# A change to a kernel

A Trainium2 kernel in raw Bass. Each change is traced through the code before it is run; then its result is given, and at the end why.

## The inputs

From the reference program:

~~~python
D_MODEL = 1024
BATCH = 1
SEQ = 1024
DEPTH = 1
DEC_BATCH = 8
DEC_SEQ = 8
PAST_LEN = 2048
PAGE_SIZE = 128
HEAD_DIM = 64
MLA_HEADS = 8
MLA_Q_RANK = 256
MLA_KV_RANK = 128
MLA_NOPE = 64
MLA_ROPE = 32
MLA_V = 64
DIL_HEADS = 8
DIL_PAIRS = ((128, 1), (512, 4), (2048, 16))
MAX_WINDOW = 2048
D_MIX = MLA_HEADS * MLA_V + DIL_HEADS * HEAD_DIM
IN_COLS = MLA_Q_RANK + MLA_KV_RANK + MLA_ROPE + 3 * DIL_HEADS * HEAD_DIM
D_FF = 2816
CONV_W = 3
ROPE_THETA = 10000.0
EPS = 1e-6
Q_BLOCK = 128
NEG = -1e30
MLA_SCALE = (MLA_NOPE + MLA_ROPE) ** -0.5
DIL_SCALE = HEAD_DIM ** -0.5
kernel_name = "hymba_mla_dilated_swa_convffn_step"
_drawn_inputs = setup_inputs
def setup_inputs(seed: int = 0) -> dict:
    key = jax.random.key(seed)
    ks = jax.random.split(key, 32)
    f32 = jnp.float32
    def nrm(k, shape, scale):
        return jax.random.normal(k, shape, f32) * scale
    def gain(k, shape):
        return 1.0 + 0.05 * jax.random.normal(k, shape, f32)
    n_pages = PAST_LEN // PAGE_SIZE
    n_pool = (DEC_BATCH * n_pages * 5) // 4
    w_buf = min(MAX_WINDOW, PAST_LEN)
    page_table = jax.random.permutation(ks[0], n_pool)[:DEC_BATCH * n_pages].reshape(DEC_BATCH, n_pages).astype(jnp.int32)
    return {
        "x_prompt": nrm(ks[1], (BATCH, SEQ, D_MODEL), 1.0),
        "x_sample": nrm(ks[2], (DEC_BATCH, DEC_SEQ, D_MODEL), 1.0),
        "cache_kv_latent": nrm(ks[3], (DEPTH, n_pool, PAGE_SIZE, MLA_KV_RANK), 1.0),
        "cache_k_rope": nrm(ks[4], (DEPTH, n_pool, PAGE_SIZE, MLA_ROPE), 1.0),
        "state_win_k": nrm(ks[5], (DEPTH, DEC_BATCH, w_buf, DIL_HEADS, HEAD_DIM), 1.0),
        "state_win_v": nrm(ks[6], (DEPTH, DEC_BATCH, w_buf, DIL_HEADS, HEAD_DIM), 1.0),
        "state_ffn_conv": nrm(ks[7], (DEPTH, DEC_BATCH, CONV_W - 1, D_FF), 1.0),
        "page_table": page_table,
        "g_attn": gain(ks[8], (DEPTH, D_MODEL)),
        "w_in": nrm(ks[9], (DEPTH, D_MODEL, IN_COLS), D_MODEL ** -0.5),
        "g_q_a": gain(ks[10], (DEPTH, MLA_Q_RANK)),
        "w_q_b": nrm(ks[11], (DEPTH, MLA_Q_RANK, MLA_HEADS * (MLA_NOPE + MLA_ROPE)), MLA_Q_RANK ** -0.5),
        "g_kv_a": gain(ks[12], (DEPTH, MLA_KV_RANK)),
        "w_uk": nrm(ks[13], (DEPTH, MLA_KV_RANK, MLA_HEADS * MLA_NOPE), MLA_KV_RANK ** -0.5),
        "w_uv": nrm(ks[14], (DEPTH, MLA_KV_RANK, MLA_HEADS * MLA_V), MLA_KV_RANK ** -0.5),
        "w_out": nrm(ks[15], (DEPTH, D_MIX, D_MODEL), D_MIX ** -0.5),
        "g_ffn": gain(ks[16], (DEPTH, D_MODEL)),
        "w_gate": nrm(ks[17], (DEPTH, D_MODEL, D_FF), D_MODEL ** -0.5),
        "w_up": nrm(ks[18], (DEPTH, D_MODEL, D_FF), D_MODEL ** -0.5),
        "conv_w": nrm(ks[19], (DEPTH, CONV_W, D_FF), CONV_W ** -0.5),
        "conv_b": nrm(ks[20], (DEPTH, D_FF), 0.01),
        "w_down": nrm(ks[21], (DEPTH, D_FF, D_MODEL), D_FF ** -0.5),
        "g_final": gain(ks[22], (D_MODEL,)),
    }
def setup_inputs(seed=0):
    import zlib
    import numpy as np
    out = dict(_drawn_inputs(seed))
    spreads = {}
    factors = {'cache_k_rope': 3.695, 'g_q_a': 8.0, 'conv_b': 8.0}
    for name, (base, spread) in spreads.items():
        noise = np.random.default_rng([zlib.crc32(name.encode()), seed]).standard_normal(out[name].shape)
        drawn = base * np.exp(spread * noise) if base else spread * noise
        out[name] = __import__('jax').numpy.asarray(drawn.astype(out[name].dtype))
    for name, factor in factors.items():
        out[name] = (out[name] * factor).astype(out[name].dtype)
    return out
~~~

## The kernel

This version passes the check below. Parts that the changes do not touch are left out, as marked.

~~~python
import concourse.bass as bass
from concourse import mybir
from contextlib import ExitStack
import numpy as np
F32 = mybir.dt.float32
F32R = mybir.dt.float32r
I32 = mybir.dt.int32
ALU = mybir.AluOpType
ACT = mybir.ActivationFunctionType
AX = mybir.AxisListType
P = 128
D_MODEL = 1024
SEQ = 1024
DEC_B = 8
DEC_T = 8
# ... lines 16 to 33 left out
PT = SEQ // P
NT = PT + 1
# ... lines 36 to 54 left out
def shape_tables():
# ... lines 56 to 80 left out
    return {
        "rot": rot, "causal": causal, "dilated": dilated, "window": window,
        "fresh": fresh, "own": own, "ident": np.eye(P, dtype=f),
        "fold": np.tile(np.eye(DEC_T, dtype=f), (P // DEC_T, 1)),
# ... lines 85 to 94 left out
    last = False
# ... lines 96 to 107 left out
def staged(eng, prep, main, count=NT, lead=None):
    turns = (count - 2) // 2
    if lead is None:
        prep(Step.of(0))
        prep(Step.of(1))
# ... lines 113 to 115 left out
    with eng.Fori(0, turns) as it:
        for u in range(2):
# ... lines 118 to 120 left out
            prep(ahead)
            main(here)
    for n in range(2 * turns + 1, count):
        here, ahead = Step.of(n), Step.of(n + 1)
        here.last = n == count - 1
        if not here.last:
            ahead.last = n + 1 == count - 1
            prep(ahead)
        main(here)
def project(nc, sem, io):
    ctx = ExitStack()
    with ctx:
# ... lines 133 to 166 left out
        S = {n: sem(n) for n in (
            "p_const wload0 wload1 wload2 wload3 xload0 xload1 rload0 rload1 w_hi w_lo p_half x_ms x_eps x_rs xn_ok xT_ps xT_hi xT_lo "
            "z0_ps z1_ps z2_ps z3_ps c_ms c_eps c_rs cn_ok cT_ps cT_hi cT_lo kr_a kr_ok d_a dq_ok dk_ok dv_ok "
            "q_ps q_nope q_a q_ok kv_ps k_nope k_rope v_ok "
            "o_c o_kr o_dq o_dk o_dv o_q o_k o_v sink").split()}
# ... lines 172 to 195 left out
        def _(sp):
# ... lines 197 to 214 left out
            def store(t, ap, dst, ready, done, count=1):
                sp.wait_ge(S[ready], t.n * count + count)
# ... lines 217 to 258 left out
            for n in "o_dk o_dv".split():
                sp.wait_ge(S[n], 16 * (PT + DEC_B))
            for n in "o_k o_v".split():
                sp.wait_ge(S[n], 16 * PT)
# ... lines 263 to 284 left out
        def _(act):
# ... lines 286 to 296 left out
            def prep(t):
# ... lines 298 to 340 left out
            def lead():
                square(Step.of(0))
                weights(0, 4)
                prep(Step.of(0))
                weights(4, 8)
                square(Step.of(1))
                prep(Step.of(1))
                weights(8, len(loads))
            staged(act, prep, main, lead=lead)
        @block.vector
        def _(dve):
# ... lines 352 to 362 left out
            def prep(t):
# ... lines 364 to 413 left out
            def lead():
                normalize(Step.of(0))
                weights(0, 4)
                prep(Step.of(0))
                weights(4, 8)
                normalize(Step.of(1))
                prep(Step.of(1))
                weights(8, len(loads))
            staged(dve, prep, main, lead=lead)
        @block.tensor
        def _(pe):
            def prep(t):
# ... lines 426 to 476 left out
            staged(pe, prep, main)
class Ring:
    def __init__(self, nc, sem, ps, tag, count):
        self.banks = [ps(f"{tag}_bank{i}", [P, 512]) for i in range(count)]
        self.S = {n: sem(f"{tag}_{n}") for n in ("bank_ps", "bank_hi", "bank_d", "bank_a")}
# ... lines 482 to 497 left out
    def ready(self, eng, e):
        eng.wait_ge(self.S["bank_ps"], self.use[e] + 1)
        return self.bank(e)
# ... lines 501 to 506 left out
class PromptSide:
    def __init__(self, nc, sem, sb, ps, io, kind, ring):
        self.nc, self.io, self.kind, self.ring = nc, io, kind, ring
# ... lines 510 to 514 left out
        self.qn = sb(t("qn"), [P, PT, 2 * self.d])
        self.kn = sb(t("kn"), [P, PT, 2 * self.d])
        self.vn = sb(t("vn"), [P, PT, 2 * HD])
        self.qh, self.kh, self.kl = (sb(t(n), [P, 2, SEQ], F32R) for n in ("qh", "kh", "kl"))
        self.ql = sb(t("ql"), [P, 2, SEQ], F32R) if kind == 0 else None
        self.vh = [sb(t(f"vh{i}"), [P, PT, 2 * HD], F32R) for i in range(2)]
        self.vl = [sb(t(f"vl{i}"), [P, PT, 2 * HD], F32R) for i in range(2)]
        self.ph, self.pl = (sb(t(n), [P, PT, 2, P], F32R) for n in ("ph", "pl"))
# ... lines 523 to 530 left out
        self.S = {n: sem(t(n)) for n in (
            "table q_in0 q_in1 k_in0 k_in1 v_in k_lo k_ok v_hi v_lo neg_go exp recip norm o_ps o_a o_d o_out0 o_out1 sink").split()}
        self.units = [(s + 2) // 2 for s in range(PT)]
        self.STEPS = PAIRS * PT
# ... lines 535 to 539 left out
    def plan(self):
        E = self.events = []
        def prep(n, what, f):
            for h in self.heads():
                E.append((("prep", n, what, h, f), 0.45))
            if self.kind == 1 and what == 1:
                E.append((("swap", n, f), 0))
        def score(k, c, h):
            E.append((("score", k, h, c), (0.18, 0.12)[self.kind] * self.chunks(k % PT)[c][1] / 128))
        E.append((("load_qk", 0), 0))
        E.append((("load_v", 0), 0))
        prep(0, 0, 0)
        prep(0, 1, 0)
        E.append((("split_v", 0), 0))
        for k in range(2):
            for h in range(2):
                score(k, 0, h)
            E.append((("exp", k), 0))
        E.append((("over", 0), 0))
        for k in range(self.STEPS):
            n, s = divmod(k, PT)
            if k:
                E.append((("out", k - 1), 0))
                if s in (0, 4):
                    E.append((("store", (k - 1) // PT, (k - 1) % PT // 4), 0))
            if k + 1 < self.STEPS:
                E.append((("over", k + 1), 0))
            if s == 0:
                if n:
                    pass
                else:
                    prep(0, 0, 1)
                prep(n, 1, 1)
# ... lines 573 to 576 left out
            if s == 5 and more:
                prep(n + 1, 0, 0)
                E.append((("split_v", n + 1), 0))
            if s == 6 and more:
                prep(n + 1, 1, 0)
            todo = []
            if k + 2 < self.STEPS:
                todo = [(c, h) for c in range(len(self.chunks((k + 2) % PT))) for h in range(2)]
            for u in range(self.units[s]):
                E.append((("turn", k, u), 0.11 * 2 * min(2, s + 1 - 2 * u)))
                if u >= 1 and todo and (u >= 3 or todo[0][0] == 0):
                    score(k + 2, *todo.pop(0))
            while todo:
                score(k + 2, *todo.pop(0))
            if k + 2 < self.STEPS:
                E.append((("exp", k + 2), 0))
            if s == 7 and more:
                prep(n + 1, 0, 1)
            E.append((("value", k), 0.36 * (s + 1)))
# ... lines 596 to 598 left out
        for e, _ in E:
            if e[0] == "prep" and e[2] == 1:
# ... lines 601 to 603 left out
    def bank_use(self, e):
        return {"prep": "hd", "score": "d", "turn": "hd"}.get(e[0])
    def sync(self, sp, e):
        S, io, nc = self.S, self.io, self.nc
        what = e[0]
        if what in ("load_qk", "load_v"):
            n = e[1]
            rows = lambda ap: ap.rearrange("(j p) c -> p j c", p=P)
            c = slice(n * 2 * self.d, (n + 1) * 2 * self.d)
            cv = slice(n * 2 * HD, (n + 1) * 2 * HD)
            q, k, v = self.src
            if what == "load_qk":
                if n:
                    self.ring.ready(sp, ("prep", n - 1, 1, self.heads()[-1], 1))
                for f in range(2):
                    j = slice(4 * f, 4 * f + 4)
                    sp.dma_start(self.qn[:, j], rows(q[0:SEQ])[:, j, c]).then_inc(S[f"q_in{f}"], 16)
                    sp.dma_start(self.kn[:, j], rows(k[0:SEQ])[:, j, c]).then_inc(S[f"k_in{f}"], 16)
                    if n == 0 and f == 0:
                        t = io["causal"][:, SEQ - 640:SEQ] if self.kind == 0 else io["dilated"]
                        sp.dma_start(self.table[:], t).then_inc(S["table"], 16)
            else:
                if n:
                    sp.wait_ge(S["v_lo"], n)
                sp.dma_start(self.vn[:], rows(v[0:SEQ])[:, :, cv]).then_inc(S["v_in"], 16)
        elif what == "store":
            n, f = e[1], e[2]
            sp.wait_ge(S["o_a"], n * PT + 4 * f + 4)
            sp.wait_ge(S["o_d"], n * PT + 4 * f + 4)
            sp.dma_start(io["s_o"][self.row0 + n, :, f * 512:(f + 1) * 512], self.ot[:, f * 512:(f + 1) * 512])\
                .then_inc(S[f"o_out{f}"], 16)
    def sync_end(self, sp):
        for f in range(2):
            sp.wait_ge(self.S[f"o_out{f}"], 16 * PAIRS)
    def gpsimd(self, pool, e):
        S, nc = self.S, self.nc
        if e[0] == "over":
            k = e[1]
            s = k % PT
            w = (s + 1) * P
            pool.wait_ge(S["recip"], k + 1)
            for h in range(2):
                p = self.pr[:, k % 2, h, 0:w]
                nc.gpsimd.tensor_scalar(p, p, self.rden[:, k % 2, h:h + 1], 1.0, ALU.mult, ALU.mult)\
                    .then_inc(S["norm"], 1)
        elif e[0] == "split_v":
            n = e[1]
            pool.wait_ge(S["v_in"], 16 * n + 16)
            if n >= 2:
                pool.wait_ge(S["o_ps"], (n - 1) * PT)
            vh, vl = self.vh[n % 2], self.vl[n % 2]
            nc.gpsimd.tensor_scalar(vh[:], self.vn[:], 1.0, 1.0, ALU.mult, ALU.mult).then_inc(S["v_hi"], 1)
            pool.wait_ge(S["v_hi"], n + 1)
            nc.gpsimd.tensor_tensor(vl[:], self.vn[:], vh[:].bitcast(F32), ALU.subtract).then_inc(S["v_lo"], 1)
    def scalar(self, act, e):
        S, R, nc = self.S, self.ring.S, self.nc
        if e[0] == "prep":
# ... lines 661 to 666 stand in the diff
                for j in range(2):
                    src = bank[j * HD:(j + 1) * HD]
                    if what == 1:
                        nc.scalar.copy(self.kl[HD:P, j, cols], src).then_inc(S["sink"], 1)
                    nc.scalar.copy(hi[0:HD, j, cols], src).then_inc((S["sink"], R["bank_hi"])[j], 1)
        elif e[0] == "swap":
            _, n, f = e
            cols = slice(f * 512, f * 512 + 512)
            self.ring.done(act, ("prep", n, 1, 0, f))
            nc.scalar.copy(self.kl[0:HD, :, cols], self.kh[HD:P, :, cols]).then_inc(S["k_ok"], 1)
        elif e[0] == "exp":
            k = e[1]
            s = k % PT
            w, last = (s + 1) * P, len(self.chunks(s)) - 1
            for h in range(2):
                self.ring.done(act, ("score", k, h, last))
                p = self.pr[:, k % 2, h, 0:w]
                nc.scalar.activation(p, p, ACT.Exp, bias=self.nm[:, k % 2, last, h:h + 1], scale=-1.0,
                                     accum_out=self.den[:, k % 2, h:h + 1]).then_inc(S["exp"], 1)
        elif e[0] == "turn":
            _, k, u = e
            m = min(2, k % PT + 1 - 2 * u)
            bank = self.ring.ready(act, e)
            if u == 0 and k:
                act.wait_ge(S["o_ps"], k)
            nc.scalar.copy(self.ph[:, 2 * u:2 * u + m], self.turned(bank, m)).then_inc(R["bank_hi"], 1)
        elif e[0] == "out":
            k = e[1]
            n, s = divmod(k, PT)
            act.wait_ge(S["o_ps"], k + 1)
            if s % 4 == 0 and n:
                act.wait_ge(S[f"o_out{s // 4}"], 16 * n)
            nc.scalar.copy(self.ot[0:HD, s * P:(s + 1) * P], self.o_bank[0:HD, 0, :]).then_inc(S["o_a"], 1)
    def vector(self, dve, e):
        S, R, nc = self.S, self.ring.S, self.nc
        if e[0] == "prep":
            _, n, what, h, f = e
            cols = slice(f * 512, f * 512 + 512)
            hi, lo, bank = (self.qh, self.kh)[what], (self.ql, self.kl)[what], self.ring.hi(dve, e)
            if self.kind == 0:
                nc.vector.tensor_tensor(lo[0:QK, h, cols], bank[0:QK], hi[0:QK, h, cols].bitcast(F32),
                                        ALU.subtract).then_inc(R["bank_d"], 1)
                return
            for j in range(2):
                nc.vector.tensor_tensor(hi[HD:P, j, cols], bank[j * HD:(j + 1) * HD],
                                        hi[0:HD, j, cols].bitcast(F32), ALU.subtract)\
                    .then_inc((S["k_lo"], R["bank_d"])[j], 1)
        elif e[0] == "score":
            _, k, h, c = e
            s = k % PT
            c0, w = self.chunks(s)[c]
            bank = self.ring.ready(dve, e)
            if k < 2:
                dve.wait_ge(S["table"], 16)
            else:
                b = k - 2
                u = min((c0 + w + 2 * P - 1) // (2 * P), self.units[b % PT])
                self.ring.ready(dve, ("turn", b, u - 1))
# ... lines 725 to 729 left out
            if c:
                self.ring.done(dve, ("score", k, h, 0))
# ... lines 732 to 736 left out
        elif e[0] == "over":
            k = e[1]
            dve.wait_ge(S["exp"], 2 * k + 2)
            nc.vector.reciprocal(self.rden[:, k % 2, :], self.den[:, k % 2, :]).then_inc(S["recip"], 1)
        elif e[0] == "turn":
            _, k, u = e
            m = min(2, k % PT + 1 - 2 * u)
            nc.vector.tensor_tensor(self.pl[:, 2 * u:2 * u + m], self.turned(self.ring.hi(dve, e), m),
                                    self.ph[:, 2 * u:2 * u + m].bitcast(F32), ALU.subtract).then_inc(R["bank_d"], 1)
        elif e[0] == "out":
            k = e[1]
            n, s = divmod(k, PT)
# ... lines 749 to 752 left out
    def tensor(self, pe, e):
        S, R, nc = self.S, self.ring.S, self.nc
        if e[0] == "prep":
            _, n, what, h, f = e
            pe.wait_ge(S[("q_in0", "q_in1", "k_in0", "k_in1")[2 * what + f]], 16 * n + 16)
            src, bank = (self.qn, self.kn)[what], self.ring.take(pe, e)
# ... lines 759 to 765 left out
        elif e[0] == "score":
            _, k, h, c = e
            n, s = divmod(k, PT)
# ... lines 769 to 772 left out
            if s % 4 == 0 and h == 0 and c == 0:
                for what in range(2):
                    self.ring.done(pe, ("prep", n, what, self.heads()[-1], s // 4))
                if self.kind == 1:
                    pe.wait_ge(S["k_ok"], self.k_units["prep", n, 1, 0, s // 4])
# ... lines 778 to 784 left out
        elif e[0] == "turn":
# ... lines 786 to 789 left out
            for i in range(min(2, k % PT + 1 - 2 * u)):
# ... lines 791 to 794 left out
        elif e[0] == "value":
            k = e[1]
            n, s = divmod(k, PT)
# ... lines 798 to 803 left out
            for u in range(self.units[s]):
                self.ring.done(pe, ("turn", k, u))
# ... lines 806 to 810 left out
class LatentSide:
    def __init__(self, nc, sem, sb, ps, io, prompt):
        self.nc, self.io = nc, io
        self.ring, self.ident, self.zero, self.zero_in = prompt.ring, prompt.ident, prompt.table, prompt.S["table"]
# ... lines 815 to 831 left out
        self.fold = sb("m_fold", [P, NS])
# ... lines 833 to 844 left out
        self.S = {n: sem("m_" + n) for n in (
            "pages const q_in w_in new_in c_new0 c_new1 c_new2 qn_ok q3_h q3_l w_h w_l rw3_h rw3_l pre_h "
            "r3_h r3_l c_hi cs neg_go turn_go exp recip stored").split()}
# ... lines 848 to 854 left out
    def plan(self):
        B = DEC_B
        E = self.events = []
        early = self.early = [("setup",), ("load", 0, 0), ("load", 0, 1), ("load", 0, 2), ("load", 0, 3), ("pre_uk",), ("pre_qn",), ("pre_qr",), ("pre_new",),
                              ("pre_lat", 0), ("pre_lat", 1), ("rows", 0)]
        early += [("load", 1, i) for i in range(4)]
        for g in range(4 * B + 6):
# ... lines 862 to 866 left out
            if b < B:
                E.append((("cT", g), 0.45))
            if 1 <= g <= 4 * B:
                E.append((("s", g - 1), 0.95))
            if h == 0 and 1 <= b <= B:
                E.append((("exp", b - 1), 0))
# ... lines 873 to 878 left out
            if h == 0 and b < B:
                E.append((("s_new", b), 0.4))
            if h == 1 and 2 <= b <= B + 1:
                E.append((("fold", b - 2), 0.9))
# ... lines 883 to 888 left out
        E.append((("final",), 2.0))
    def bank_use(self, e):
        if e[0] in ("pre_qr", "rT", "o", "final"):
            return "a"
        if e[0] in ("s", "s_new"):
            return "d"
        if e[0] in ("pre_uk", "pre_qn", "pre_new", "pre_lat", "cT", "fold", "p", "p_new"):
# ... lines 896 to 898 left out
    def sync(self, sp, e):
        S, io = self.S, self.io
        if e[0] == "setup":
# ... lines 902 to 907 left out
            for i in range(2):
                sp.dma_start(self.fresh[i * NS:(i + 1) * NS, :], io["fresh"]).then_inc(S["const"], 16)
                sp.dma_start(self.fold[i * NS:(i + 1) * NS, :], io["ident"][0:NS, 0:NS]).then_inc(S["const"], 16)
            sp.wait_ge(S["pages"], 16)
        elif e[0] == "load":
# ... lines 913 to 915 left out
            if b == 2 and h == 0:
# ... lines 917 to 919 left out
                self.ring.ready(sp, ("pre_uk",))
            if b >= 3:
                self.ring.ready(sp, ("cT", 4 * (b - 3) + 3))
# ... lines 923 to 933 left out
        elif e[0] == "final":
# ... lines 935 to 938 left out
    def gpsimd(self, pool, e):
        S, nc = self.S, self.nc
        if e[0] == "rows":
            g = e[1]
            b, h = divmod(g, 4)
            r3, r = self.r3[g % 2], self.r[b % 2][:, 4 * h:4 * h + 4, :]
            pool.wait_ge(S[f"r_in{b % 2}{h}"], 64 * (b // 2) + 64)
            if g >= 2:
                self.ring.ready(pool, ("rT", g - 2))
            nc.gpsimd.tensor_scalar(r3[:, :, 0:ROPE], r, 1.0, 1.0, ALU.mult, ALU.mult).then_inc(S["r3_h"], 1)
            nc.gpsimd.tensor_scalar(r3[:, :, 2 * ROPE:], r, 1.0, 1.0, ALU.mult, ALU.mult).then_inc(S["r3_h"], 1)
            pool.wait_ge(S["r3_h"], 2 * g + 2)
            nc.gpsimd.tensor_tensor(r3[:, :, ROPE:2 * ROPE], r, r3[:, :, 0:ROPE].bitcast(F32), ALU.subtract)\
                .then_inc(S["r3_l"], 1)
        elif e[0] == "c_split":
            _, b, i = e
            if i == 0:
                if b:
                    self.ring.ready(pool, ("o", b - 1))
                else:
                    self.ring.ready(pool, ("pre_lat", 1))
            for h in ((0, 1), (1, 2), (3,))[i]:
                pool.wait_ge(S[f"c_in{b % 3}{h}"], 64 * (b // 3) + 64)
            if i == 2:
                pool.wait_ge(S[f"c_new{b % 3}"], 16 * (b // 3) + 16)
            parts = ([(P, 0, 6)], [(P, 6, 12)], [(P, 12, 16), (DEC_T, 16, 17)])[i]
            for n, j0, j1 in parts:
                c, hl = self.c[b % 3][0:n, j0:j1, :], self.c_hl[0:n, j0:j1, :]
                nc.gpsimd.tensor_scalar(hl[:, :, 0:P], c, 1.0, 1.0, ALU.mult, ALU.mult).then_inc(S["c_hi"], 1)
            pool.wait_ge(S["c_hi"], 4 * b + (1, 2, 4)[i])
            for n, j0, j1 in parts:
                c, hl = self.c[b % 3][0:n, j0:j1, :], self.c_hl[0:n, j0:j1, :]
                last = nc.gpsimd.tensor_tensor(hl[:, :, P:], c, hl[:, :, 0:P].bitcast(F32), ALU.subtract)
                if j1 != PAGES:
                    last.then_inc(S["cs"], 1)
    def scalar(self, act, e):
        S, R, nc = self.S, self.ring.S, self.nc
        k = e[0]
        bank = self.ring.ready(act, e) if self.bank_use(e) in ("a", "hd") else None
        if k == "setup":
            act.wait_ge(S["q_in"], 32)
            nc.scalar.copy(self.qn.rearrange("p (h c) -> p h c", h=HEADS), self.q[:, :, 0:NOPE]).then_inc(S["qn_ok"], 1)
            nc.scalar.copy(self.q3[:, :, 0:ROPE], self.q[:, :, NOPE:]).then_inc(S["q3_h"], 1)
            nc.scalar.copy(self.q3[:, :, ROPE:2 * ROPE], self.q[:, :, NOPE:]).then_inc(S["q3_h"], 1)
            act.wait_ge(S["new_in"], 32)
            nc.scalar.copy(self.rw3[:, 0:ROPE], self.rw[:]).then_inc(S["rw3_h"], 1)
            nc.scalar.copy(self.rw3[:, 2 * ROPE:], self.rw[:]).then_inc(S["rw3_h"], 1)
            act.wait_ge(S["w_in"], 16)
            nc.scalar.copy(self.wuv_h[:], self.wuv).then_inc(S["w_h"], 1)
        elif k == "pre_uk":
            nc.scalar.copy(self.ukT_h, bank[:].rearrange("p (i n) -> p i n", i=PAIRS)).then_inc(R["bank_hi"], 1)
        elif k == "pre_qn":
            nc.scalar.copy(self.qnT_h, bank[:, 0:PAIRS * NS].rearrange("p (i n) -> p i n", i=PAIRS)).then_inc(R["bank_hi"], 1)
        elif k == "pre_qr":
            nc.scalar.copy(self.q_r[:].rearrange("p b (h t) -> p b h t", h=HEADS),
                           bank[0:3 * ROPE].rearrange("p (h b t) -> p b h t", h=HEADS, b=DEC_B)).then_inc(R["bank_a"], 1)
        elif k == "pre_new":
            nc.scalar.copy(self.rwT[:], bank[0:3 * ROPE, P:P + NS]).then_inc(S["pre_h"], 1)
            nc.scalar.copy(self.cwT_h[:], bank[:, 0:NS]).then_inc(R["bank_hi"], 1)
        elif k == "pre_lat":
            i = e[1]
# ... lines 1000 to 1008 stand in the diff
            self.ring.done(act, ("s", 4 * b + 3))
            p = self.pr[self.half(b), :]
            nc.scalar.activation(p, p, ACT.Exp, bias=self.st[self.half(b), 4:5], scale=-1.0,
                                 accum_out=self.st[self.half(b), 6:7]).then_inc(S["exp"], 1)
        elif k == "p":
            _, b, i = e
            if b:
                self.ring.ready(act, ("o", b - 1))
            nc.scalar.copy(self.pT[:, 8 * i:8 * i + 8, 0:NS], bank[:].rearrange("p (j n) -> p j n", j=8))\
                .then_inc(R["bank_hi"], 1)
        elif k == "p_new":
            nc.scalar.copy(self.pT[0:DEC_T, PAGES, 0:NS], bank[0:DEC_T, 0:NS]).then_inc(R["bank_hi"], 1)
        elif k == "o":
            b = e[1]
            act.wait_ge(S["recip"], 2 * b + 2)
            if b:
                self.ring.ready(act, ("fold", b - 1))
            nc.scalar.activation(self.oe[:], bank[:, 0:2 * P], ACT.Copy, scale=self.st[:, 7:8]).then_inc(R["bank_a"], 1)
        elif k == "fold":
            b = e[1]
            nc.scalar.copy(self.ol_h[:, :, b * DEC_T:(b + 1) * DEC_T],
                           bank[:, 0:NS].rearrange("p (h t) -> p h t", h=HEADS)).then_inc(R["bank_hi"], 1)
        elif k == "final":
            o = bank[:].rearrange("p (i e n) -> p i e n", i=PAIRS, e=2)
            nc.scalar.copy(self.oT[0:HD], o[0:HD, :, 0]).then_inc(S["pre_h"], 1)
            nc.scalar.copy(self.oT[HD:P], o[HD:P, :, 1]).then_inc(R["bank_a"], 1)
    def mine(self, t, i):
        return t[:].rearrange("p b (i e t) -> p e b i t", i=PAIRS, e=2)[:, i]
    def latent(self, bank):
        return bank[:, 0:PAIRS * NS].rearrange("p (i b t) -> p b i t", i=PAIRS, b=DEC_B)
    def vector(self, dve, e):
        S, R, nc = self.S, self.ring.S, self.nc
        sub = lambda out, a, b: nc.vector.tensor_tensor(out, a, b.bitcast(F32), ALU.subtract)
        k = e[0]
        if k == "setup":
            dve.wait_ge(S["q3_h"], 2)
            sub(self.q3[:, :, 2 * ROPE:], self.q[:, :, NOPE:], self.q3[:, :, 0:ROPE]).then_inc(S["q3_l"], 1)
            dve.wait_ge(S["rw3_h"], 2)
            sub(self.rw3[:, ROPE:2 * ROPE], self.rw[:], self.rw3[:, 0:ROPE]).then_inc(S["rw3_l"], 1)
            dve.wait_ge(S["w_h"], 1)
            sub(self.wuv_l[:], self.wuv, self.wuv_h[:]).then_inc(S["w_l"], 1)
        elif k == "pre_uk":
            bank = self.ring.hi(dve, e)
            sub(self.ukT_l, bank[:].rearrange("p (i n) -> p i n", i=PAIRS), self.ukT_h).then_inc(R["bank_d"], 1)
        elif k == "pre_qn":
            bank = self.ring.hi(dve, e)
            sub(self.qnT_l, bank[:, 0:PAIRS * NS].rearrange("p (i n) -> p i n", i=PAIRS), self.qnT_h).then_inc(R["bank_d"], 1)
        elif k == "pre_new":
            bank = self.ring.hi(dve, e)
            sub(self.cwT_l[:], bank[:, 0:NS], self.cwT_h[:]).then_inc(R["bank_d"], 1)
        elif k == "pre_lat":
            i = e[1]
            bank = self.ring.hi(dve, e)
            sub(self.mine(self.q_l, i), self.latent(bank), self.mine(self.q_h, i)).then_inc(R["bank_d"], 1)
        elif k == "cT":
            g = e[1]
            bank = self.ring.hi(dve, e)
            sub(self.cT_l[g % 2][:], bank[:], self.cT_h[g % 2][:]).then_inc(R["bank_d"], 1)
        elif k in ("s", "s_new"):
            b, h = divmod(e[1], 4) if k == "s" else (e[1], 4)
            rows = self.half(b)
            bank = self.ring.ready(dve, e)
# ... lines 1071 to 1074 left out
            if e == ("s_new", 0):
                dve.wait_ge(S["const"], 64)
                dve.wait_ge(self.zero_in, 16)
            if b >= 2:
                self.ring.ready(dve, ("p_new", b - 2))
                self.ring.ready(dve, ("p", b - 2, 1))
            low, at = HUGE, 0
            if k == "s":
                self.ring.done(dve, ("s", e[1] - 1) if h else ("s_new", b))
# ... lines 1084 to 1087 left out
        elif k == "p":
            _, b, i = e
            if i == 0:
                dve.wait_ge(S["exp"], b + 1)
# ... lines 1092 to 1101 left out
        elif k == "fold":
# ... lines 1103 to 1107 left out
    def tensor(self, pe, e):
        S, R, nc = self.S, self.ring.S, self.nc
# ... lines 1110 to 1115 left out
        if k == "pre_uk":
# ... lines 1117 to 1126 left out
        elif k == "pre_qr":
# ... lines 1128 to 1138 left out
        elif k == "pre_lat":
            j = e[1]
            self.ring.done(pe, ("pre_uk",))
# ... lines 1142 to 1148 left out
        elif k == "cT":
# ... lines 1150 to 1162 left out
        elif k in ("s", "s_new"):
# ... lines 1164 to 1167 left out
            if k == "s":
                i = e[1] % 2
                self.ring.done(pe, ("cT", e[1]))
# ... lines 1171 to 1173 left out
            else:
                if b == 0:
                    self.ring.done(pe, ("pre_new",))
                    self.ring.done(pe, ("pre_qr",))
                    self.ring.done(pe, ("pre_lat", 1))
                    self.ring.done(pe, ("pre_lat", 0))
                t = slice(b * DEC_T, (b + 1) * DEC_T)
                x, xl, y, out = self.cwT_h[:, t], self.cwT_l[:, t], self.rwT[:, t], bank[:, 0:DEC_T]
                product(out, ((qh, x), (qh, xl), (ql, x), (qr, y))).then_inc(R["bank_ps"], 1)
        elif k in ("p", "p_new"):
            b = e[1]
            rows = self.half(b)
            one = self.ident[rows, rows]
            pe.wait_ge(S["exp"], b + 1)
            pe.sem_inc(S["turn_go"])
            if k == "p":
                for j in range(8):
                    at = (8 * e[2] + j) * P
                    last = nc.tensor.transpose(bank[:, j * NS:(j + 1) * NS], self.pr[rows, at:at + P], one)
                last.then_inc(R["bank_ps"], 1)
            else:
                nc.tensor.transpose(bank[0:DEC_T, 0:NS], self.pr[rows, PAST:PAST + DEC_T], one).then_inc(R["bank_ps"], 1)
        elif k == "o":
            b = e[1]
            pe.wait_ge(S["cs"], 3 * b + 3)
            self.ring.done(pe, ("p", b, 1))
            self.ring.done(pe, ("p_new", b))
            terms = [(self.pT[:, j, :], self.c_hl[:, j, :]) for j in range(PAGES)]
            terms += [(self.pT[0:DEC_T, PAGES, :], self.c_hl[0:DEC_T, PAGES, :])]
            product(bank[:, 0:2 * P], terms).then_inc(R["bank_ps"], 1)
        elif k == "fold":
            b = e[1]
            self.ring.done(pe, ("o", b))
            if b == 0:
                pe.wait_ge(S["const"], 64)
            product(bank[:, 0:NS], [(self.oe[:, i * P:(i + 1) * P], self.fold[:]) for i in range(2)])\
                .then_inc(R["bank_ps"], 1)
        elif k == "final":
            self.ring.done(pe, ("fold", DEC_B - 1))
            pe.wait_ge(S["w_l"], 1)
            for h in range(HEADS):
                cols = slice(h // 2 * P, h // 2 * P + P)
                last = product(bank[:, h * NS:(h + 1) * NS], ((self.wuv_h[:, cols], self.ol_h[:, h]),
                                                                (self.wuv_h[:, cols], self.ol_l[:, h]),
                                                                (self.wuv_l[:, cols], self.ol_h[:, h])))
            last.then_inc(R["bank_ps"], 1)
def weave(sides, spans):
    timed = []
    for i, (side, (a, b)) in enumerate(zip(sides, spans)):
        for n, e in enumerate(side.early if i else ()):
            timed.append((0.005 + 0.002 * n, i, e))
        total, t = sum(w for _, w in side.events), 0
        for e, w in side.events:
            timed.append((a + (b - a) * t / total, i, e))
            t += w
    return [(i, e) for _, i, e in sorted(timed, key=lambda x: x[0])]
def turns_of(order, later):
# ... lines 1231 to 1238 stand in the diff
        ps = lambda n, s: ctx.enter_context(nc.psum_tensor(n, s, F32))
        ring = Ring(nc, sem, ps, "a", 7)
        prompt = PromptSide(nc, sem, sb, ps, io, 0, ring)
        sample = LatentSide(nc, sem, sb, ps, io, prompt)
        sides = (prompt, sample)
        turns = turns_of(weave(sides, ((0, 1), (0.09, 0.97))), LATENT_LATER)
        ring.plan(turns, sides)
        block = ctx.enter_context(nc.Block())
        @block.sync
        def _(sp):
            for i, e in turns["sync"]:
                sides[i].sync(sp, e)
            for side in sides:
                side.sync_end(sp)
        @block.gpsimd
        def _(pool):
            for i, e in turns["gpsimd"]:
                sides[i].gpsimd(pool, e)
        @block.scalar
        def _(act):
            for i, e in turns["scalar"]:
                sides[i].scalar(act, e)
        @block.vector
        def _(dve):
            for i, e in turns["vector"]:
                sides[i].vector(dve, e)
        @block.tensor
        def _(pe):
            for i, e in turns["tensor"]:
                sides[i].tensor(pe, e)
class WindowSide:
    def __init__(self, nc, sem, sb, ps, io, prompt):
        self.nc, self.io = nc, io
        self.ring, self.ident = prompt.ring, prompt.ident
        self.window = sb("w_window", [P, WIN_KEYS])
        self.own = sb("w_own", [P, HW])
        self.fold = sb("w_fold", [P, DEC_T])
        self.qT_h, self.qT_l = sb("w_qth", [P, PAIRS, NS], F32R), sb("w_qtl", [P, PAIRS, NS], F32R)
        self.qb_h, self.qb_l = ([sb(f"w_qb{n}{i}", [P, i * NS + PAIRS * STEP], F32R) for i in range(2)] for n in "hl")
        self.k = [sb(f"w_k{i}", [P, 4, HW]) for i in range(3)]
        self.v = [sb(f"w_v{i}", [P, 4, HW]) for i in range(2)]
        self.v_h = [sb(f"w_vh{i}", [P, 4, HW], F32R) for i in range(2)]
        self.v_l = [sb(f"w_vl{i}", [P, 4, HW], F32R) for i in range(2)]
        self.kT_h = [sb(f"w_kth{i}", [P, 512], F32R) for i in range(2)]
        self.kT_l = [sb(f"w_ktl{i}", [P, 512], F32R) for i in range(2)]
        self.pr = sb("w_p", [P, WIN_KEYS])
        self.pT = sb("w_pt", [P, 12, 2 * NS], F32R)
        self.o = sb("w_o", [P, HW])
        self.q = self.o[0:NS, :]
        self.oT = sb("w_ot", [P, PAIRS, NS])
        self.st = sb("w_st", [P, 6])
        self.SC, self.O = (ps(f"w_{n}_ps", [P, 512]) for n in "so")
        self.S = {n: sem("w_" + n) for n in (
            "const q_in k_in0 k_in1 k_in2 k_new0 k_new1 k_new2 v_in0 v_in1 v_new0 v_new1 pads neg_go turn_go "
            "qb s_ps s_free exp recip v_hi v_ok o_ps o_ok stored").split()}
        self.plan()
    KEYS = ((96, 96, 96, 96), (96 + DEC_T, 96, 96, 96), (P, P, P, P))
    AT = (0, 384, 776)
    def plan(self):
        B = DEC_B
        E = self.events = []
        self.early = [("setup",)] + [("load_k", m) for m in range(3)] + [("pre",), ("load_v", 0), ("load_v", 1), ("q_block", 0), ("q_block", 1)]
        for g in range(12 * B + 14):
            b, j = divmod(g, 12)
            if b < B:
                E.append((("k_turn", g), 0.5))
            if 1 <= g <= 12 * B:
                E.append((("score", g - 1), 0.56))
                if j % 4 == 0:
# ... lines 1308 to 1310 left out
                    if j == 0:
                        E.append((("exp", b - 1), 0))
                        if b + 1 < B:
                            E.append((("q_block", b + 1), 0))
# ... lines 1315 to 1317 left out
            if j % 4 == 1 and 0 <= m < 3 * B:
                E.append((("v_split", m), 0))
                if m + 2 < 3 * B:
                    E.append((("load_v", m + 2), 0))
            if j % 4 == 0 and 1 <= m <= 3 * B:
                E.append((("value", (m - 1) // 3, (m - 1) % 3), 2.0))
            if j == 1 and 2 <= b:
                E.append((("fold", b - 2), 0.9))
        E.append((("final",), 0))
    def bank_use(self, e):
        return {"pre": "hd", "k_turn": "hd", "p_turn": "hd", "fold": "a"}.get(e[0])
# ... lines 1329 to 1340 left out
    def sync(self, sp, e):
        S, io = self.S, self.io
        if e[0] == "setup":
            sp.dma_start(self.q[:], io["s_dq"][SEQ:TOK, :]).then_inc(S["q_in"], 16)
        elif e[0] == "pre":
            for i in range(2):
                sp.dma_start(self.window[i * NS:(i + 1) * NS, :], io["window"]).then_inc(S["const"], 16)
                sp.dma_start(self.own[i * NS:(i + 1) * NS, :], io["own"]).then_inc(S["const"], 16)
            sp.dma_start(self.fold[:], io["fold"]).then_inc(S["const"], 16)
        elif e[0] == "load_k":
            m = e[1]
            if m >= 3:
                self.ring.ready(sp, ("k_turn", 4 * (m - 3) + 3))
            self.rows(sp, self.k[m % 3], "state_win_k", "s_win_k", m, f"k_in{m % 3}", f"k_new{m % 3}")
        elif e[0] == "load_v":
            m = e[1]
            if m >= 2:
                sp.wait_ge(S["v_ok"], m - 1)
            self.rows(sp, self.v[m % 2], "state_win_v", "s_win_v", m, f"v_in{m % 2}", f"v_new{m % 2}")
        elif e[0] == "final":
            self.ring.done(sp, ("fold", DEC_B - 1))
            sp.dma_start(io["s_o"].rearrange("k p t -> p k t")[:, PAIRS:, SEQ:TOK], self.oT[:]).then_inc(S["stored"], 16)
    def sync_end(self, sp):
        sp.wait_ge(self.S["stored"], 16)
    def gpsimd(self, pool, e):
        S, nc = self.S, self.nc
        if e[0] == "setup":
            for a in (*self.qb_h, *self.qb_l):
                nc.gpsimd.memset(a[:].bitcast(F32), 0.0).then_inc(S["pads"], 1)
        elif e[0] == "v_split":
            m = e[1]
            b, u = divmod(m, 3)
            pool.wait_ge(S[f"v_in{m % 2}"], 16 * (m // 2) + 16)
            if u == 1:
                pool.wait_ge(S[f"v_new{m % 2}"], 16 * len([x for x in range(m + 1) if x % 3 == 1 and x % 2 == m % 2]))
            if m >= 2:
                pool.wait_ge(S["o_ps"], m - 1)
            v, hi, lo = self.v[m % 2], self.v_h[m % 2], self.v_l[m % 2]
            parts = ([(FAR_ROWS, 0, 4)], [(FAR_ROWS + DEC_T, 0, 1), (FAR_ROWS, 1, 4)], [(P, 0, 4)])[u]
            for n, t0, t1 in parts:
                nc.gpsimd.tensor_scalar(hi[0:n, t0:t1], v[0:n, t0:t1], 1.0, 1.0, ALU.mult, ALU.mult).then_inc(S["v_hi"], 1)
            pool.wait_ge(S["v_hi"], m + 1 + (m + 2) // 3)
            for n, t0, t1 in parts:
                last = nc.gpsimd.tensor_tensor(lo[0:n, t0:t1], v[0:n, t0:t1], hi[0:n, t0:t1].bitcast(F32), ALU.subtract)
            last.then_inc(S["v_ok"], 1)
    def scalar(self, act, e):
        S, R, nc = self.S, self.ring.S, self.nc
        bank = self.ring.ready(act, e) if self.bank_use(e) else None
        if e[0] == "pre":
            nc.scalar.copy(self.qT_h[:], bank[:, 0:PAIRS * NS].rearrange("p (i n) -> p i n", i=PAIRS)).then_inc(R["bank_hi"], 1)
        elif e[0] == "q_block":
            b = e[1]
            if b == 0:
                act.wait_ge(S["pads"], 4)
                self.ring.done(act, ("pre",))
            if b >= 2:
                act.wait_ge(S["s_ps"], 12 * (b - 1))
            for qb, qT in ((self.qb_h[b % 2], self.qT_h), (self.qb_l[b % 2], self.qT_l)):
                block = qb[:, b % 2 * NS:].rearrange("p (i n) -> p i n", i=PAIRS)
                for i in range(2):
                    r = slice(i * HD, (i + 1) * HD)
                    nc.scalar.copy(block[r, :, i * DEC_T:(i + 1) * DEC_T],
                                   qT[r, :, b * DEC_T:(b + 1) * DEC_T].bitcast(F32)).then_inc(S["qb"], 1)
# ... lines 1404 to 1409 stand in the diff
            rows = self.half(b)
            act.wait_ge(S["s_free"], 3 * b + 3)
            nc.scalar.activation(self.pr[rows, :], self.pr[rows, :], ACT.Exp, bias=self.st[rows, 2:3], scale=-1.0,
                                 accum_out=self.st[rows, 4:5]).then_inc(S["exp"], 1)
        elif e[0] == "p_turn":
            _, b, i = e
            if b:
                act.wait_ge(S["o_ps"], 3 * b)
            t, n, r = ((slice(0, 8), 8, FAR_ROWS + DEC_T), (slice(8, 12), 4, P))[i]
            nc.scalar.copy(self.pT[0:r, t, 0:NS], bank[0:r, 0:n * NS].rearrange("p (j n) -> p j n", j=n))\
                .then_inc(R["bank_hi"], 1)
        elif e[0] == "fold":
            b = e[1]
            nc.scalar.copy(self.oT[:, :, b * DEC_T:(b + 1) * DEC_T],
                           bank[:, 0:PAIRS * DEC_T].rearrange("p (i t) -> p i t", i=PAIRS)).then_inc(R["bank_a"], 1)
    def vector(self, dve, e):
        S, R, nc = self.S, self.ring.S, self.nc
        sub = lambda out, a, b: nc.vector.tensor_tensor(out, a, b.bitcast(F32), ALU.subtract)
        if e[0] == "pre":
            bank = self.ring.hi(dve, e)
            sub(self.qT_l[:], bank[:, 0:PAIRS * NS].rearrange("p (i n) -> p i n", i=PAIRS), self.qT_h[:])\
                .then_inc(R["bank_d"], 1)
        elif e[0] == "k_turn":
            g = e[1]
            w = sum(self.KEYS[g % 12 // 4])
            bank = self.ring.hi(dve, e)
            sub(self.kT_l[g % 2][:, 0:w], bank[:, 0:w], self.kT_h[g % 2][:, 0:w]).then_inc(R["bank_d"], 1)
        elif e[0] == "score":
            g = e[1]
            b, j = divmod(g, 12)
            if j % 4 != 3:
                return
            u, rows = j // 4, self.half(b)
            w = sum(self.KEYS[u])
            cols = slice(self.AT[u], self.AT[u] + w)
            dve.wait_ge(S["s_ps"], g + 1)
            if g == 3:
                dve.wait_ge(S["const"], 80)
            if b >= 2:
                self.ring.ready(dve, ("p_turn", b - 2, 1))
            low = HUGE
            if u:
                dve.wait_ge(S["s_free"], 3 * b + u)
                low = self.st[rows, u - 1:u]
            dve.sem_inc(S["neg_go"])
            nc.vector.tensor_tensor_reduce(
                out=self.pr[rows, cols], in0=self.SC[rows, 0:w], in1=self.window[rows, cols], scale=-DIL_SCALE,
                scalar=low, op0=ALU.add, op1=ALU.min, accum_out=self.st[rows, u:u + 1]).then_inc(S["s_free"], 1)
        elif e[0] == "p_turn":
            _, b, i = e
            if i == 0:
                dve.wait_ge(S["exp"], b + 1)
                if b:
                    dve.wait_ge(S["o_ok"], b)
                for h in range(2):
                    nc.vector.reciprocal(self.st[h * NS:(h + 1) * NS, 5:6], self.st[self.half(b), 4:5]).then_inc(S["recip"], 1)
# ... lines 1466 to 1469 left out
        elif e[0] == "value":
# ... lines 1471 to 1475 left out
            self.ring.ready(dve, ("fold", b - 1) if b else ("pre",))
            nc.vector.scalar_tensor_tensor(self.o[:], self.O[:], self.st[:, 5:6], self.own[:], ALU.mult, ALU.mult)\
                .then_inc(S["o_ok"], 1)
    def tensor(self, pe, e):
        S, R, nc = self.S, self.ring.S, self.nc
        bank = self.ring.take(pe, e) if self.bank_use(e) else None
        if e[0] == "pre":
# ... lines 1483 to 1487 left out
        elif e[0] == "k_turn":
# ... lines 1489 to 1500 left out
        elif e[0] == "score":
# ... lines 1502 to 1509 left out
            self.ring.done(pe, ("k_turn", g))
# ... lines 1511 to 1515 left out
            last.then_inc(S["s_ps"], 1)
        elif e[0] == "p_turn":
            _, b, i = e
            rows = self.half(b)
            pe.wait_ge(S["exp"], b + 1)
# ... lines 1521 to 1527 left out
        elif e[0] == "value":
# ... lines 1529 to 1540 left out
        elif e[0] == "fold":
            b = e[1]
            pe.wait_ge(S["o_ok"], b + 1)
            for i in range(PAIRS):
                last = nc.tensor.matmul(bank[:, i * DEC_T:(i + 1) * DEC_T], self.o[:, i * P:(i + 1) * P], self.fold[:],
                                        start=True, stop=True)
            last.then_inc(R["bank_ps"], 1)
def dilated_attention(nc, sem, io):
    with ExitStack() as ctx:
        sb = lambda n, s, d=F32: ctx.enter_context(nc.sbuf_tensor(n, s, d))
        ps = lambda n, s: ctx.enter_context(nc.psum_tensor(n, s, F32))
        ring = Ring(nc, sem, ps, "l", 5)
# ... lines 1553 to 1555 left out
        turns = turns_of(weave(sides, ((0, 1), (0.04, 0.97))), DILATED_LATER)
# ... lines 1557 to 1580 left out
def output_projection(nc, sem, io):
    acc, hT_h, hT_l = io["acc"], io["hT_h"], io["hT_l"]
    ctx = ExitStack()
    with ctx:
# ... lines 1585 to 1599 left out
        S = {n: sem("o_" + n) for n in (
            "const x_in w_in0 w_in1 w_in2 w_in3 w_in4 w_in5 w_in6 w_in7 t_in w_hi w_lo t_hi t_lo m_ps h_ok ms eps rs hn_ok x_ps x_hi x_lo c_half pad").split()}
# ... lines 1602 to 1604 left out
        def _(sp):
# ... lines 1606 to 1614 left out
            sp.dma_start(acc[0:NS, PT, :], io["x_sample"]).then_inc(S["x_in"], 16)
            load(Step.of(1), slice(P, 2 * P), P)
            sp.wait_ge(S["w_lo"], KC)
            sp.dma_start(acc[:, 0:PT, :], io["x_prompt"].rearrange("(t p) d -> p t d", p=P)).then_inc(S["x_in"], 16)
            with sp.Fori(2, PT) as n:
                load(Step(n, None, None), bass.ds(n * P, P), P)
            load(Step.of(PT), slice(SEQ, TOK), NS)
# ... lines 1622 to 1662 left out
        def _(dve):
            nc.vector.memset(acc[NS:P, PT, :], 0.0).then_inc(S["pad"], 1)
# ... lines 1665 to 1697 left out
        def _(pe):
            def prep(t):
# ... lines 1700 to 1719 left out
            staged(pe, prep, main)
def gated_mlp(nc, sem, io):
# ... lines 1722 to 1729 left out
    with ctx:
# ... lines 1731 to 1754 left out
        S = {n: sem("f_" + n) for n in (
            "const rows g_in u_in d_in g_hi u_hi d_hi g_lo u_lo d_lo g_ps u_ps d_ps coef_ps coef copied gx_ok tap1 conv "
            "conv_s1 conv_s silu mul_s mul a_hi a_lo d_add pad c_half ms eps rs y_ok out out0 out1 last_ps last_ev sink").split()}
# ... lines 1758 to 1767 left out
        def _(sp):
# ... lines 1769 to 1794 left out
            def tail(i):
                for t in range(NT):
                    sp.wait_ge(S["y_ok"], t + 1)
                    dst, n = (io["y_prompt"][t * P:(t + 1) * P, :], P) if t < PT else (io["y_sample"], NS)
# ... lines 1799 to 2105 left out
~~~

## The check

Each version is built for the chip and then run in the instruction-level simulator with its race detector on. The run must end, and the outputs must be finite and agree with the reference within bounds. A version can fail by a data race, a semaphore race, a deadlock, NaN or inf, wrong values, a read of memory that it has not written, or a refusal by the build. The simulator fills memory that was never written with NaN and refuses most reads of bytes that still belong to an earlier tile. The race detector takes semaphore waits and drains, with what follows from them, as order. Queue order serves between TensorE's matmuls and transposes, except in the row-tile case below; on another engine it does not order a compute instruction's write after an earlier compute instruction's read, whatever the distance. It also counts as data races, when nothing orders them, two engines on one PSUM bank and 32-partition quadrant, reads included; two matmuls from different row tiles of one tiling mode into one bank and quadrant; and two Pool instructions in which different Q7 cores both read or both write the same 16 partitions, the cores being counted from each operand's start partition. A wait on an engine's compute instruction covers its earlier compute instructions. Most reads of SBUF or PSUM bytes last written under another tensor's name are refused, padding included.

## Change 1, to the kernel above

~~~diff
--- before.py
+++ after.py
@@ -661,6 +661,9 @@
             _, n, what, h, f = e
             cols = slice(f * 512, f * 512 + 512)
             hi, bank = (self.qh, self.kh)[what], self.ring.ready(act, e)
+            if n:
+                last = n * PT - 1
+                self.ring.ready(act, ("score", last - 4, 1, 0) if what == 0 and f == 0 else ("score", last, 1, f))
             if self.kind == 0:
                 nc.scalar.copy(hi[0:QK, h, cols], bank[0:QK]).then_inc(R["bank_hi"], 1)
             else:
@@ -1000,9 +1003,13 @@
             nc.scalar.copy(self.mine(self.q_h, i), self.latent(bank)).then_inc(R["bank_hi"], 1)
         elif k == "cT":
             g = e[1]
+            if g >= 2:
+                self.ring.ready(act, ("s", g - 2))
             nc.scalar.copy(self.cT_h[g % 2][:], bank[:]).then_inc(R["bank_hi"], 1)
         elif k == "rT":
             g = e[1]
+            if g >= 2:
+                self.ring.ready(act, ("s", g - 2))
             nc.scalar.copy(self.rT[g % 2][:], bank[0:3 * ROPE]).then_inc(R["bank_a"], 1)
         elif k == "exp":
             b = e[1]
@@ -1231,8 +1238,22 @@
     return {eng: [x for _, x in sorted(((n + later.get(eng, {}).get((x[0], x[1][0]), 0), x) for n, x in enumerate(order)),
                                        key=lambda at: at[0])]
             for eng in ("sync", "gpsimd", "scalar", "vector", "tensor")}
-LATENT_LATER = {}
-DILATED_LATER = {}
+LATENT_LATER = {
+    "gpsimd": {(0, "over"): 8, (0, "split_v"): 11},
+    "scalar": {(0, "exp"): 1, (0, "out"): 4, (0, "prep"): -1, (0, "turn"): -2, (1, "cT"): 2, (1, "exp"): 5,
+        (1, "final"): 8, (1, "p"): -1, (1, "pre_qr"): 8, (1, "pre_uk"): -3, (1, "setup"): 5},
+    "vector": {(0, "out"): -1, (0, "prep"): 1, (0, "score"): -1, (1, "cT"): 4, (1, "fold"): 3, (1, "p"): 1,
+        (1, "s"): 2, (1, "s_new"): 1, (1, "setup"): 9},
+    "tensor": {(0, "prep"): -1, (0, "turn"): -2, (1, "cT"): 2, (1, "final"): 5, (1, "fold"): 1, (1, "o"): -1,
+        (1, "p"): 3},
+}
+DILATED_LATER = {
+    "gpsimd": {(1, "v_split"): -15},
+    "scalar": {(0, "exp"): 3, (0, "out"): 4, (0, "prep"): -3, (0, "swap"): 5, (1, "exp"): 3, (1, "fold"): 2,
+        (1, "k_turn"): -1, (1, "q_block"): -4},
+    "vector": {(0, "over"): -3, (0, "score"): -1, (1, "pre"): 3, (1, "score"): 1, (1, "value"): 2},
+    "tensor": {(0, "prep"): -5, (0, "turn"): -2, (0, "value"): 2, (1, "k_turn"): -1, (1, "score"): 1},
+}
 def latent_attention(nc, sem, io):
     with ExitStack() as ctx:
         sb = lambda n, s, d=F32: ctx.enter_context(nc.sbuf_tensor(n, s, d))
@@ -1404,6 +1425,8 @@
         elif e[0] == "k_turn":
             g = e[1]
             w = sum(self.KEYS[g % 12 // 4])
+            if g >= 2:
+                act.wait_ge(S["s_ps"], g - 1)
             nc.scalar.copy(self.kT_h[g % 2][:, 0:w], bank[:, 0:w]).then_inc(R["bank_hi"], 1)
         elif e[0] == "exp":
             b = e[1]
~~~

### Trace

1. Hunks in order.
(a) `PromptSide.scalar` "prep": for n ≥ 1 Activation waits on a "score" count before it rewrites `qh`/`kh` (and `kl` when kind is 1).
(b) `LatentSide.scalar`: "cT" and "rT" wait for `("s", g - 2)` from g = 2.
(c) `LATENT_LATER`/`DILATED_LATER` go from empty to per-engine position offsets, so the event order of every queue but SP's changes, and with it ring bank order and `bank_ps`/`bank_hi`/`bank_d`/`bank_a` counts.
(d) `WindowSide` "k_turn": Activation waits `s_ps >= g - 1`.
No tensor, shape, bank or semaphore is added.

2. How offsets act. The key is `n + later...get((side, type), 0)`, and `sorted` is stable. All events of one type on one engine shift equally, so order inside a type is kept. Single-type counters (`exp`, `recip`, `norm`, `o_a`, `s_ps`, `v_ok`) keep their meaning. Ring counts mix types. `ring.plan(turns, sides)` is given the shifted turns, but its body (lines 482 to 497) is left out.

3. Hunk (a), buffers. n = 1: `last` = 7. For what 0, f 0 the wait is `("score", 3, 1, 0)`. `qh` columns 0..511 feed query tiles s = 0..3, and head 1 of step 3 is the last such reader. For what 0, f 1 it is `("score", 7, 1, 1)`, the final score of the pair. For what 1, f 0 it is `("score", 7, 1, 0)`: key chunk 0 is last read there, since `todo` lists (0,0),(0,1),(1,0),(1,1). For f 1 it is (7,1,1). This assumes step 7 splits at column 512; `chunks` is left out. `ql` and the DVE half of `kh` are written after `ring.hi`, so behind this wait. "swap" on Activation (+5) follows prep (-3), behind it too.

4. Hunk (a), can the wait cycle? prep(1,0,0) is emitted at k = 5, and score 3 was emitted during k = 1. prep(1,1,0) is emitted at k = 6, and score 7 during k = 5. In the dilated kernel PE prep moves -5, crossing, among others, over, out, exp and neighbouring scores. Each prep takes one bank of five, and PE does not wait for Activation's prep before issuing the next score. n = 3 repeats this with 23 and 19. No cycle appears.

5. Hunk (b). PE emits cT(g) before s(g-1). Activation at g = 2 waits for s(0), whose inputs are cT(0) and rT(0), both earlier on Activation. DVE moves cT +4 and s +2: where the two were adjacent, s(g-1) now precedes cT(g), but it needs cT(g-1), not cT(g), and an iteration of at least three events leaves cT(g-1) at key +4 ahead of s(g-1) at about +6. `cT_l` is written after `ring.hi`, hence after s(g-2). The last trip, g = 31, waits for s(29). Closed.

6. Hunk (d). `act.wait_ge(S["s_ps"], g - 1)` means scores 0..g-2 done, exactly the users of `kT_h[g % 2]`. g = 2 needs 1, g = 95 needs 94. Score g-2 requires `done(("k_turn", g-2))`, older on all engines. DVE writes `kT_l` after that Activation copy.

7. Can `q_block: -4` jump ahead of "pre" on Activation? It waits `self.ring.done(act, ("pre",))`, which needs Activation's own "pre" copy. Early times: pre 0.013, load_v 0.015 and 0.017, q_block(0) 0.019. Prompt weight per pair: prep 1.8, scores 0.12·36·2 = 8.64, turns 7.92, values 12.96, so 31.32 and 125.28 in all. exp(1), over(0), over(1) and prep(0,0,1) sit at 1.62/125.28 = 0.01293, prep(0,1,1) at 2.07/125.28 = 0.0165. With pre at N: load_v N+1, prep N+2, load_v N+3, q_block(0) N+4. Its key is N, a tie with pre, and the stable sort puts pre first. It holds with no margin, on one head per prep for kind 1 and full-width chunks.

8. Same spot, other engines. DVE pre (+3) is at N+3; ahead of it stand over(0) at N-6, over(1) at N-5 and prep(0,1,1) at N+2. over(1) needs exp(1): originally N-4, key N-1 on Activation, before q_block at N. prep(0,1,1) on Activation is at N-1. over(0) ties at N-6 with the last score of k = 1 (N-5, shifted -1), and the score wins by position. No cycle.

9. Latent start. Total weight 149.76. With pre_uk as 0: exp(0) -2, setup -12, pre_qr 3, exp(1) 4, pre_lat 10 and 11. Activation keys: setup -7, pre_uk -3, exp(0) -1, pre_qn 2, exp(1) 5, pre_new 8, pre_qr 11. DVE setup is -3, after Activation's -7, so `q3_h` and `w_h` come. over(1) at 6 finds exp(1) at 5. `pre_qr` late on Activation is awaited by name only in `s_new`, through `done`. Its bank stays held a little, out of seven.

10. `out: 4` against `turn: -2` on Activation. out(k) at n; turn(k+2,0) waits `o_ps`, i.e. value(k+1), which presumably needs `o_a` of out(k). The shortest run between is about nine events: 9 - 2 = 7 > 4. At the tail, k = 30 has four turns: turn(31,0) at n + 8, key n + 6. Order stays.

11. `v_split: -15` on Pool. It waits `o_ps >= m - 1`, while overs behind it feed PE turns. v_split(m) follows value(m-1) by one iteration, so value(m-2) is about five iterations back; at two window events plus roughly three prompt events each, that is about 25 positions. Fifteen does not reach it while k_turn and score still run. Likewise over +8 behind c_split needs `o` of b-1; lines placing c_split and p are left out, so that spacing is not confirmed.

12. Buffers that lean on order. `pr` is rewritten by DVE score after `ready(("turn", b, u-1))`; `den` and `rden` follow through that chain. `ph` waits `o_ps`; `pl` follows `ring.hi`. For `pr` of the latent side DVE waits on both p_new and p, so PE `p: 3` crossing p_new is covered. Activation "p" waits `o` of b-1 before `pT`; "p_new" has its bank wait on PE. `o_bank` is read by Activation on partitions 0..63; the DVE half is left out. The Trainium skill's PSUM page makes collisions per bank and quadrant, and ring consumers remain chained `hi` then DVE.

13. Weighing. Every reordered writer traced has a wait, and the three new waits guard order which moving events could take away. The riskiest spot is q_block(0) before pre on Activation, a tie closed by the stable sort; next, the unseen spacing of c_split and p for a deadlock. The forecast is a pass, with deadlock as the main alternative.

Verdict before the run: it passes the check (chance of passing: 82 in 100).

### Result

The version passed the check. It also gave the right result on a Trainium2 chip.

## Why change 1 passed

A near version failed with a data race:

~~~text
RaceCondition: Single-core race (core 0)
WRITE(w_kth0) without proper synchronization with prior op READ(w_kth0) which is PE instruction #3204, but this WRITE is only synchronized with PE instructions through #3201.
Prior Instruction I-12006 :  PE Matmult out=[dt.float32@w_s_ps_set:[[512, 128], [1, 512]]] in=[dt.float32r@w_kth0_set:[[512, 128], [1, 512]], dt.float32r@w_qbl0_set:[[576, 128], [1, 128]]] start_tensor_calc=False stop_tensor_calc=False tile_size=(128, 128) tile_position=(0, 0)  update:S[w_s_ps]++1
[cut]
~~~

From that version to this one:

~~~diff
--- before.py
+++ after.py
@@ -662,4 +662,7 @@
             cols = slice(f * 512, f * 512 + 512)
             hi, bank = (self.qh, self.kh)[what], self.ring.ready(act, e)
+            if n:
+                last = n * PT - 1
+                self.ring.ready(act, ("score", last - 4, 1, 0) if what == 0 and f == 0 else ("score", last, 1, f))
             if self.kind == 0:
                 nc.scalar.copy(hi[0:QK, h, cols], bank[0:QK]).then_inc(R["bank_hi"], 1)
@@ -1001,7 +1004,11 @@
         elif k == "cT":
             g = e[1]
+            if g >= 2:
+                self.ring.ready(act, ("s", g - 2))
             nc.scalar.copy(self.cT_h[g % 2][:], bank[:]).then_inc(R["bank_hi"], 1)
         elif k == "rT":
             g = e[1]
+            if g >= 2:
+                self.ring.ready(act, ("s", g - 2))
             nc.scalar.copy(self.rT[g % 2][:], bank[0:3 * ROPE]).then_inc(R["bank_a"], 1)
         elif k == "exp":
@@ -1419,4 +1426,6 @@
             g = e[1]
             w = sum(self.KEYS[g % 12 // 4])
+            if g >= 2:
+                act.wait_ge(S["s_ps"], g - 1)
             nc.scalar.copy(self.kT_h[g % 2][:, 0:w], bank[:, 0:w]).then_inc(R["bank_hi"], 1)
         elif e[0] == "exp":
~~~

The weakest place is the double-buffered `kT_h[g % 2]`. Before the change, PE ran `("score", g - 2)` ahead of `("k_turn", g)`. Activation's `self.ring.ready(act, e)`, a wait on PE's k_turn(g) `bank_ps`, therefore also covered the last matmul that reads this buffer. `DILATED_LATER` puts PE's k_turn at -1 and score at +1. Where the two were adjacent, k_turn(g) now comes first, and that `bank_ps` count no longer covers the score.

The near version has the tables without the wait. Its message names a read of `w_kth0` by PE #3204, a matmul into `w_s_ps` that increments `w_s_ps`, while the write is ordered only through #3201. The message does not name the writer. The only printed writer of `kT_h` is Activation's k_turn copy, and the repair puts its wait directly before that copy.

`act.wait_ge(S["s_ps"], g - 1)` restores the order: scores run in order and each adds 1, so g - 1 means scores 0 to g - 2 are done. The printed wait of that score is for k_turn(g - 2), which is older on each engine; its other lines are left out, but the run ended, so no deadlock came of it.

The deciding rule, that a wait on an engine's compute instruction covers its earlier compute instructions and no later ones, comes from the check's text and the message. The PSUM skill page says that matmuls complete in program order. This version also gave the right result on a chip.

The trace in hindsight. The forecast was right. Step 6 decided it: the counts 1 at g = 2 and 94 at g = 95 are right, though it never showed PE's k_turn passing a score. Its "exactly the users" is too strong: every other one of those scores reads the other buffer.

False, step 4: "does not wait for Activation's prep before issuing the next score". At `s % 4 == 0`, h 0, c 0, PE calls `self.ring.done` for both preps, so score 8 waits; no cycle follows, as the awaited score 7 is older.

False, step 13: "the three new waits". The diff adds four wait calls.

False in part, step 5: "PE emits cT(g) before s(g-1)" is plan order. With PE's cT offset of 2, s(g-1) comes first wherever the two were adjacent; it needs cT(g-1) and rT(g-1), not cT(g), so no cycle follows. Steps 2, 3 and 7 to 12 rested partly on left-out lines or estimates. The pass settles the doubt about deadlock in step 11 in the simulator.

To carry over. When a reordering moves one engine's instructions relative to each other, look for each buffer whose reuse was covered only by a wait on a later instruction of the reading engine, and check that an order which still covers the reader, such as a wait on the reader's own semaphore, now stands before the rewrite.
